# A change to a kernel

A Trainium2 kernel in Tile. Each change is traced through the code before it is run; then its result is given, and at the end why.

## The inputs

From the reference program:

~~~python
D_MODEL = 1024
BATCH = 1
SEQ = 1024
DEPTH = 2
GRID_W = 64
CTX_LEN = 256
EPS = 1e-6
MLA_HEADS = 8
MLA_NOPE = 64
MLA_ROPE = 32
MLA_V = 64
MLA_Q_RANK = 384
MLA_KV_RANK = 256
MLA_SCALE = (MLA_NOPE + MLA_ROPE) ** -0.5
ROPE_BASE = 10000.0
Q_BLOCK = 128
CM_CHUNK = 128
CM_GROUPS = 4
CM_GROUP_DIM = 128
CM_WIDTH = CM_GROUPS * CM_GROUP_DIM
GLA_HEADS = 4
GLA_DK = 128
GLA_DV = 256
GLA_GATE_RANK = 16
GLA_TAU = 16.0
GLA_CHUNK = 64
D_FF = 4 * D_MODEL
E_Q = MLA_Q_RANK
E_KV = E_Q + MLA_KV_RANK
E_R = E_KV + MLA_ROPE
E_U = E_R + CM_WIDTH
EVEN_IN = E_U + CM_WIDTH
EVEN_MIX = MLA_HEADS * MLA_V + CM_WIDTH
O_K = GLA_HEADS * GLA_DK
O_V = O_K + GLA_HEADS * GLA_DV
O_ZF = O_V + GLA_GATE_RANK
O_ZB = O_ZF + GLA_GATE_RANK
O_Q = O_ZB + GLA_HEADS * GLA_DK
ODD_MIX = GLA_HEADS * GLA_DV
ODD_IN = O_Q + ODD_MIX
N_EVEN = (DEPTH + 1) // 2
N_ODD = DEPTH // 2
kernel_name = "hybrid_mla_chunkmlp_gla_dit"
F32 = jnp.float32
_first_inputs = setup_inputs
~~~

The reference program's inputs, by name, type and shape:

~~~text
x: float32 [1, 1024, 1024]
c: float32 [1, 1024]
ctx: float32 [1, 256, 1024]
c_ctx: float32 [1024]
ada_w: float32 [2, 1024, 6144]
ada_b: float32 [2, 6144]
norm1_g: float32 [2, 1024]
norm2_g: float32 [2, 1024]
mlp_w1: float32 [2, 1024, 4096]
mlp_w2: float32 [2, 4096, 1024]
ev_w_in: float32 [1, 1024, 1696]
ev_q_norm: float32 [1, 384]
ev_w_uq: float32 [1, 384, 768]
ev_kv_norm: float32 [1, 256]
ev_w_ukv: float32 [1, 256, 1024]
ev_cm_norm: float32 [1, 128]
ev_cm_ws: float32 [1, 4, 128, 128]
ev_cm_bs: float32 [1, 4, 128]
ev_w_out: float32 [1, 1024, 1024]
od_w_in: float32 [1, 1024, 3104]
od_w_gf: float32 [1, 16, 512]
od_b_gf: float32 [1, 512]
od_w_gb: float32 [1, 16, 512]
od_b_gb: float32 [1, 512]
od_o_norm: float32 [1, 256]
od_w_out: float32 [1, 1024, 1024]
final_g: float32 [1024]
~~~

## The kernel

This version passes the check below. Parts that the changes do not touch are left out, as marked.

~~~python
from contextlib import ExitStack
import concourse.bass as bass
import concourse.tile as tile
from concourse import mybir
from concourse.masks import make_identity
from concourse._compat import with_exitstack
F32 = mybir.dt.float32
F32R = mybir.dt.float32r
U8 = mybir.dt.uint8
AF = mybir.ActivationFunctionType
ALU = mybir.AluOpType
AX = mybir.AxisListType
P = 128
D = 1024
ND = D // P
SEQ = 1024
CTX = 256
TOK = SEQ + CTX
EPS = 1e-6
TCS = ((0, 512), (512, 512), (1024, 256))
HEADS = 8
MLA_SCALE = 96.0 ** -0.5
NFF = 32
GH = 4
TAU_INV = 1.0 / 16.0
DK_SCALE = 128.0 ** -0.5
V_N1, V_N2, V_ADAB = 0, 16, 32
V_QN = V_ADAB + 2 * 48
V_KVN = V_QN + 3
V_CM = V_KVN + 2
V_BGF = V_CM + 1
V_BGB = V_BGF + 4
V_ON = V_BGB + 4
V_FG = V_ON + 2
NV = V_FG + 8
NSLOT = 43
ORDER = "taxtaxctaxtawyctawywwyww"
NTMP = 9
VPRE = (8, 9, 0, 1, 2, 3)
VSIDE = ((4, 5), (6, 7))
CATS = 4
PREP = "135789abcd"
class Later:
    def __init__(self):
        self.q = []
    def add(self, delay, fn):
        self.q.append([delay, fn])
    def tick(self):
        for e in self.q:
            e[0] -= 1
        ready = [e for e in self.q if e[0] <= 0]
        self.q = [e for e in self.q if e[0] > 0]
        for e in ready:
            e[1]()
    def flush(self):
        while self.q:
            self.tick()
@with_exitstack
def kernel_body(
    ctx: ExitStack,
    tc: tile.TileContext,
    xT: bass.AP,
    cvec: bass.AP,
    adaT: bass.AP,
# ... lines 65 to 80 left out
):
    nc = tc.nc
    uid = [0]
    def nm(s):
        uid[0] += 1
        return f"{s}{uid[0]}"
    cst = ctx.enter_context(tc.tile_pool(name="cst", bufs=1))
    sp = ctx.enter_context(tc.tile_pool(name="slots", bufs=NSLOT))
    tp = ctx.enter_context(tc.tile_pool(name="temps", bufs=NTMP))
    sm = ctx.enter_context(tc.tile_pool(name="small", bufs=8))
    dr = ctx.enter_context(tc.tile_pool(name="scratch", bufs=1, space=bass.MemoryType.DRAM))
    raws = ctx.enter_context(tc.tile_pool(name="raws", bufs=3))
    banks = ctx.enter_context(tc.tile_pool(name="banks", bufs=8, space=bass.MemoryType.PSUM))
    def const(shape, dt=F32, n="c"):
        n = nm(n)
        return cst.tile(shape, dt, name=n, tag=n)
    def slot(shape, dt=F32, n="s"):
        return sp.tile([P] + shape, dt, name=nm(n), tag="s")
    def tmp(shape, dt=F32, n="t"):
        return tp.tile([P] + shape, dt, name=nm(n), tag="t")
    def small(w, n="m"):
        return sm.tile([P, w], F32, name=nm(n), tag="m%d" % w)
    def bank(shape, n="b"):
        return banks.tile([P] + shape, F32, name=nm(n), tag="b")
    def f(ap):
        return ap.bitcast(F32)
    cat = dr.tile([8, P, TOK], F32, name="cat", tag="cat")
    xsp = dr.tile([ND, P, SEQ], F32, name="xsp", tag="xsp")
    vsp = dr.tile([GH, 10, P, 256], F32, name="vsp", tag="vsp")
    rsp = dr.tile([8, P, SEQ], F32, name="rsp", tag="rsp")
    gsp = dr.tile([GH, 2, P, TOK], F32, name="gsp", tag="gsp")
    def rounded(eng, dst, src):
        if eng is nc.scalar:
            eng.copy(dst, src)
        else:
            eng.tensor_scalar(dst, src, 1.0, 1.0, op0=ALU.mult, op1=ALU.mult)
    def split(dst, src, hi=None, lo=None):
        rounded(hi or nc.scalar, dst[0], src)
        (lo or nc.vector).tensor_sub(dst[1], src, f(dst[0]))
    def split_w(raw, n=1024, hi=None, lo=None):
        w = slot([n], F32R, n="whi"), slot([n], F32R, n="wlo")
        split(w, raw, hi, lo)
        return w
    def load_w(src, n=1024):
        raw = raws.tile([P, n], F32, name=nm("raw"), tag="raw")
        nc.sync.dma_start(raw, src)
        return split_w(raw, n)
    class Weights:
        def __init__(self, depth=2):
            self.todo, self.got, self.depth = [], [], depth
        def add(self, *thunks):
            self.todo += thunks
        def fill(self, n):
            while self.todo and len(self.got) < n:
                self.got.append(self.todo.pop(0)())
        def take(self, depth=None):
            self.fill(1 + (self.depth if depth is None else depth))
            return self.got.pop(0)
    def mm3(ps, a, b, start, stop):
        (ah, al), (bh, bl) = a, b
        nc.tensor.matmul(ps, lhsT=ah, rhs=bh, start=start, stop=False)
        nc.tensor.matmul(ps, lhsT=ah, rhs=bl, start=False, stop=False)
        nc.tensor.matmul(ps, lhsT=al, rhs=bh, start=False, stop=stop)
    def gemm_k(outs, h, ks=range(ND), nk=ND):
        for k in ks:
            cs = slice(k * P, (k + 1) * P)
            for ps, (hi, lo) in outs:
                mm3(ps, (hi[:, cs], lo[:, cs]), h[k], k == 0, k == nk - 1)
    def gemm(ps, w, h, nk=ND):
        gemm_k([(ps, w)], h, range(nk), nk)
    def sumsq(acc, xa, n, add=None):
        if acc is None:
            acc = tmp([n], n="acc")
            nc.scalar.activation(acc, xa, AF.Square)
        else:
            sq = tmp([n], n="sq")
            nc.scalar.activation(sq, xa, AF.Square)
            (add or nc.vector).tensor_add(acc, acc, sq)
        return acc
    def rstd_begin(acc, n, dim):
        nb = n // P
        ps = bank([512])[:, :nb]
        for b in range(nb):
            nc.tensor.matmul(ps[:, b:b + 1], lhsT=acc[:, b * P:(b + 1) * P], rhs=ones[:, 0:1], start=True, stop=True)
        y = small(4, n="rs")[:, :nb]
        nc.vector.tensor_scalar(y, ps, 1.0 / dim, EPS, op0=ALU.mult, op1=ALU.add)
        nc.gpsimd.tensor_tensor(y, y, mhalf[:, :nb], op=ALU.pow)
        nc.vector.tensor_mul(acc.rearrange("p (b t) -> p b t", t=P),
                             ident.rearrange("p (o t) -> p o t", o=1).to_broadcast([P, nb, P]),
                             y.rearrange("p (b o) -> p b o", o=1).to_broadcast([P, nb, P]))
        return acc, n
    def rstd_end(begun, keep=False):
        acc, n = begun
        ps = bank([512])[:, :n]
        nc.tensor.matmul(ps, lhsT=ones[:, :P], rhs=acc, start=True, stop=True)
        if keep:
            return ps
        y = tmp([n], n="rstd")
        nc.scalar.copy(y, ps)
        return y
    def rstd_of(acc, n, dim, keep=False):
        return rstd_end(rstd_begin(acc, n, dim), keep)
    def small_rstd(y, ss, dim):
        nc.gpsimd.tensor_scalar(y, ss, 1.0 / dim, EPS, op0=ALU.mult, op1=ALU.add)
        nc.gpsimd.tensor_tensor(y, y, mhalf[:, :y.shape[1]], op=ALU.pow)
    def new_acts(nk, n):
        out = []
        for k in range(nk):
            if n == 512:
                t = slot([2, n], F32R, n="h")
                out.append((t[:, 0], t[:, 1]))
            else:
                if k % 2 == 0:
                    t = slot([2, 2, n], F32R, n="h")
                out.append((t[:, k % 2, 0], t[:, k % 2, 1]))
        return out
    def norm_hi(x, y, ab, d, dst, n):
        a, b = ab
        t = tmp([n], n="xn")
        nc.vector.scalar_tensor_tensor(t, x, a[:, d:d + 1], y, op0=ALU.mult, op1=ALU.mult)
        nc.scalar.activation(dst[0], t, AF.Identity, bias=b[:, d:d + 1])
        def lo():
            nc.vector.scalar_tensor_tensor(dst[1], t, b[:, d:d + 1], f(dst[0]), op0=ALU.add, op1=ALU.subtract)
        return lo
    def apply_norm(x, y, ab, d, dst, n):
        norm_hi(x, y, ab, d, dst, n)()
    class Acts(list):
        tiles = ()
    def load_x(src, t0, n):
        out = Acts()
        out.tiles = []
        per = 1024 // n
        for d in range(0, ND, per):
            t = slot([per, n], n="x")
            nc.sync.dma_start(t, src[d:d + per, :, t0:t0 + n].rearrange("d p t -> p d t"))
            out += [t[:, i] for i in range(per)]
            out.tiles.append(t)
        return out
    mods = {}
    def mod(l, part, w):
        if (l, part, w) not in mods:
            mods[l, part, w] = const([P, ND], n="mod")
        return mods[l, part, w]
    def ada_tile(l, part, d):
        t = slot([D], n="ada")
        nc.sync.dma_start(t, adaT[l, part * ND + d])
        return t
    def ada_dot(t, l, part, w, d):
        j = slot([D], n="adaj")
        nc.gpsimd.tensor_mul(j, t, sc[w])
        nc.scalar.activation(j, j, AF.Copy, accum_out=mod(l, part, w)[:, d:d + 1])
    def ada_end(l, part, w, d0=0, d1=ND):
        m = mod(l, part, w)[:, d0:d1]
        c0 = V_ADAB + l * 48 + part * ND
        nc.vector.tensor_add(m, m, vec[:, c0 + d0:c0 + d1])
        if part in (1, 4):
            g0 = (V_N1 if part == 1 else V_N2) + l * ND
            nc.vector.scalar_tensor_tensor(m, m, 1.0, vec[:, g0 + d0:g0 + d1], op0=ALU.add, op1=ALU.mult)
    def ada_reduce(t, l, part, w, d):
        j = slot([D], n="adaj")
        nc.vector.tensor_tensor_reduce(j, t, sc[w], scale=1.0, scalar=0.0, op0=ALU.mult, op1=ALU.add,
                                       accum_out=mod(l, part, w)[:, d:d + 1])
    def ada(l, part, which):
        for d in range(ND):
            t = ada_tile(l, part, d)
            for w in which:
                (ada_dot if w == which[-1] else ada_reduce)(t, l, part, w, d)
            yield
        for w in which:
            ada_end(l, part, w)
    def run(gen, n=None):
        for _ in gen:
            if n is not None:
                n -= 1
                if n <= 0:
                    return
    def chain(*gens):
        for g in gens:
            yield from g
    sc = []
    def condition(i):
        t = slot([D], n="sc")
        nc.sync.dma_start(t, cvec[i:i + 1, :].to_broadcast([P, D]))
        sc.append(t)
        return lambda: nc.scalar.activation(t, t, AF.Silu)
    vec = const([P, NV], n="vec")
    nc.sync.dma_start(vec, vecs)
    ones = const([P, 256], n="ones")
    nc.vector.memset(ones, 1.0)
    mhalf = const([P, 8], n="mhalf")
    nc.vector.memset(mhalf, -0.5)
    ident = const([P, P], n="ident")
    make_identity(nc, ident)
    wq, wk = {}, {}
    def k_weights(j):
        raw = tmp([256], n="wkr")
        nc.sync.dma_start(raw, ev_ukvk[j])
        wk[j] = tmp([2, 256], F32R, n="wk")
        split((wk[j][:, 0], wk[j][:, 1]), raw)
    def q_weights(h):
        raw = tmp([384], n="wqr")
        nc.sync.dma_start(raw, ev_uq[h])
        wq[h] = slot([2, 384], F32R, n="wq")
        split((wq[h][:, 0], wq[h][:, 1]), raw)
    def even_proj():
        later = Later()
        xs = [load_x(xT, *TCS[0]), None, None]
        accs = [None] * 3
        ys = [None] * 3
        hs = [new_acts(ND, 512), None, None]
        wu = []
        pus = {}
        us = {}
        gb = const([P, ND], n="gb")
        ab, g0 = V_ADAB + ND, V_N1
        nc.vector.scalar_tensor_tensor(gb, vec[:, ab:ab + ND], 1.0, vec[:, g0:g0 + ND], op0=ALU.add, op1=ALU.mult)
        tiles = {}
        raw_u = {}
        def fetch(k):
            tiles[k] = {p: ada_tile(0, p, k) for p in (1, 0)}
            if k % 2 == 0:
                raw_u[k] = slot([1024], n="raw")
                nc.sync.dma_start(raw_u[k], ev_wu[k // 2])
        def u_weights(k):
            w = split_w(raw_u.pop(k), lo=nc.vector if k == 2 else nc.gpsimd)
            for e in range(2):
                wu.append((w[0][:, e * 512:(e + 1) * 512], w[1][:, e * 512:(e + 1) * 512]))
        def first_mods(k):
            for p in (1, 0):
                ada_reduce(tiles[k][p], 0, p, 0, k)
                m = mod(0, p, 0)[:, k:k + 1]
                if p == 1:
                    nc.scalar.activation(m, m, AF.Identity, scale=vec[:, V_N1 + k:V_N1 + k + 1], bias=gb[:, k:k + 1])
                else:
                    nc.scalar.activation(m, m, AF.Identity, bias=vec[:, V_ADAB + k:V_ADAB + k + 1])
        js = {}
        def ctx_mul(k):
            for p in (1, 0):
                js[p, k] = slot([D], n="adaj")
                nc.gpsimd.tensor_mul(js[p, k], tiles[k][p], sc[1])
            del tiles[k]
        def ctx_sum(k):
            for p in (1, 0):
                j = js.pop((p, k))
                nc.scalar.activation(j, j, AF.Copy, accum_out=mod(0, p, 1)[:, k:k + 1])
        def u_norm(i, k):
            w = 0 if i < 2 else 1
            return norm_hi(xs[i][k], ys[i], (mod(0, 1, w), mod(0, 0, w)), k, hs[i][k], TCS[i][1])
        def u_step(i, k):
            n = TCS[i][1]
            if k == 0:
                pus[i] = [bank([512])[:, :n] for _ in range(4)]
            for q, (a, b) in enumerate(((0, 0), (1, 0), (0, 1))):
                for g in range(4):
                    nc.tensor.matmul(pus[i][g], lhsT=wu[k][a][:, g * P:(g + 1) * P], rhs=hs[i][k][b],
                                     start=k == 0 and q == 0, stop=k == ND - 1 and q == 2)
        def u_out(i):
            n = TCS[i][1]
            per = 1024 // n
            for g in range(4):
                if g % per == 0:
                    t = slot([per, n], n="u")
                us[i, g] = t[:, g % per]
                us[i, g, "t"] = t
                nc.scalar.activation(us[i, g], pus[i][g], AF.Gelu_apprx_tanh)
        def v_weights(half):
            return [load_w(ev_win[half * 2 + j]) for j in range(2)]
        SP, PE, ACT = mybir.EngineType.SP, mybir.EngineType.PE, mybir.EngineType.Activation
# ... lines 349 to 351 left out
        for d in range(ND):
            accs[0] = sumsq(accs[0], xs[0][d], 512)
        begun = rstd_begin(accs[0], 512, D)
        silu()
        fetch(0)
# ... lines 357 to 362 left out
        lo()
        xs[1] = load_x(xT, *TCS[1])
        fetch(2)
        LAGU, CTXP, STAT = 4, 5, 2
        for k in range(ND + LAGU):
# ... lines 368 to 378 left out
            if k == 0:
                for d in range(ND):
                    accs[1] = sumsq(accs[1], xs[1][d], 512, nc.gpsimd)
            if k == STAT:
                begun = rstd_begin(accs[1], 512, D)
                hs[1] = new_acts(ND, 512)
            if k == 2:
                silu()
# ... lines 387 to 403 left out
                u_out(0)
        for k in range(CTXP, ND):
            for p in (1, 0):
                ada_reduce(tiles[k][p], 0, p, 1, k)
        u_out(1)
        tiles.clear()
        in_order.close()
        xs[0] = xs[1] = None
        xs[2] = load_x(xT, *TCS[2])
        for p in (1, 0):
            ada_end(0, p, 1)
        wsT = slot([4, P], n="wsT")
        nc.sync.dma_start(wsT, cm_wsT.rearrange("g s t -> s g t"))
        bsb = slot([4, P], n="bsb")
        nc.sync.dma_start(bsb, cm_bs.rearrange("(o g) t -> o (g t)", o=1).to_broadcast([P, 512]))
        def v_block(half, b, wv):
            i, o = divmod(b, 4)
            ps = bank([512])[:, :256]
            bs = slice(o * P, (o + 1) * P)
            for k in range(ND):
                hh, hl = hs[i][k]
                cs = slice((k % 4) * 256, (k % 4) * 256 + 256)
                wk = wv[k // 4]
                mm3(ps, (hh[:, bs], hl[:, bs]), (wk[0][:, cs], wk[1][:, cs]), k == 0, k == ND - 1)
            vg = tmp([2, P], n="vg")
            nc.scalar.activation(vg.rearrange("p g c -> p (g c)"), ps, AF.Gelu_apprx_tanh)
            sq = tmp([2, P], n="vsq")
            nc.vector.tensor_mul(sq, vg, vg)
            ms, y = small(2), small(2)
            nc.vector.reduce_sum(ms, sq, axis=AX.X)
            small_rstd(y, ms, 128)
            for g in range(2):
                nc.vector.tensor_scalar_mul(vg[:, g], vg[:, g], y[:, g:g + 1])
            def mix():
                pm = bank([512])[:, :256]
                for g in range(2):
                    nc.tensor.matmul(pm[:, g * P:(g + 1) * P], lhsT=vg[:, g], rhs=wsT[:, half * 2 + g],
                                     start=True, stop=True)
                m = tmp([2, P], n="m")
                nc.vector.scalar_tensor_tensor(
                    m, pm.rearrange("p (g c) -> p g c", g=2), vec[:, V_CM:V_CM + 1],
                    bsb[:, half * 2:half * 2 + 2], op0=ALU.mult, op1=ALU.add)
                for g in range(2):
                    uv = us[i, half * 2 + g][:, bs]
                    nc.vector.tensor_mul(uv, uv, m[:, g])
            later.add(3, mix)
        def v_store(half, i):
            t0, n = TCS[i]
            g = half * 2
            if n == 512:
                nc.gpsimd.dma_start(cat[4 + g:6 + g, :, t0:t0 + n].rearrange("d p t -> p d t"), us[i, g, "t"])
            elif half == 1:
                nc.gpsimd.dma_start(cat[4:8, :, t0:t0 + n].rearrange("d p t -> p d t"), us[i, 0, "t"])
        bg = chain(*(ada(0, p, (0, 1)) for p in (2, 3, 4, 5)))
        for b in range(8):
            v_block(0, b, wv)
            if b > 2:
                run(bg, 1)
            if b == 2:
                for d in range(ND):
                    accs[2] = sumsq(accs[2], xs[2][d], 256)
                hs[2] = new_acts(ND, 256)
            later.tick()
            if b == 4:
                begun = rstd_begin(accs[2], 256, D)
            if b == 5:
                ys[2] = rstd_end(begun)
                for k in range(ND):
                    u_norm(2, k)()
        for k in range(ND):
            u_step(2, k)
        xs[2] = None
        wu.clear()
        u_out(2)
        later.tick()
        for b in (8, 9):
            v_block(0, b, wv)
            if b == 8:
                wv1 = v_weights(1)
            later.tick()
        for b in range(10):
            v_block(1, b, wv1)
            run(bg, 1)
            later.tick()
            if b == 2:
                v_store(0, 0)
                v_store(0, 1)
            if b == 7:
                lat_w = [load_w(ev_win[7 + j]) for j in range(3)]
        later.add(4, lambda: [v_store(1, i) for i in range(3)])
        lat = []
        for w0, nw, g0 in ((7, 2, V_KVN), (4, 3, V_QN)):
            ws = lat_w
            parts = []
            for i, (t0, n) in enumerate(TCS):
                pss = []
                acc = None
                for j in range(3):
                    ps = bank([512])[:, :n]
                    gemm(ps, ws[j], hs[i])
                    pss.append(ps)
                    if j < nw:
                        acc = sumsq(acc, ps, n)
                    else:
                        k_rope(ps, i, t0, n)
                    run(bg, 1)
                    later.tick()
                dst = new_acts(nw, n)
                parts.append(dst)
                begun = []
                def begin(acc=acc, n=n, nw=nw, begun=begun):
                    begun.append(rstd_begin(acc, n, nw * P))
                def norm(pss=pss, n=n, nw=nw, g0=g0, dst=dst, begun=begun):
                    y = rstd_end(begun[0])
                    for j in range(nw):
                        t = tmp([n], n="ln")
                        nc.vector.scalar_tensor_tensor(t, pss[j], vec[:, g0 + j:g0 + j + 1], y,
                                                       op0=ALU.mult, op1=ALU.mult)
                        split(dst[j], t)
                later.add(1, begin)
                later.add(2, norm)
                if i == 1 and w0 == 7:
                    lat_w = [load_w(ev_win[4 + j]) for j in range(3)]
                if i == 0 and w0 == 4:
                    wv = load_w(ev_ukvv)
                if i == 1 and w0 == 4:
                    k_weights(0)
                    q_weights(0)
            lat.append(parts)
        return lat, later, bg, wv
    ropes, krs = [], []
    plain = const([P, 2], n="plain")
    nc.vector.memset(plain, 1.0)
    nc.vector.memset(plain[96:128, 0:1], 0.0)
    nc.vector.memset(plain[32:64, 1:2], 0.0)
    def k_rope(ps, i, t0, n):
        t = tmp([n], n="kt")
        if i < 2:
            cs = slot([2, n], n="rope")
            nc.sync.dma_start(cs, rope[:, :, t0:t0 + n].rearrange("e p t -> p e t"))
            ropes.append(cs)
            nc.vector.tensor_mul(t[0:64], ps[0:64], cs[0:64, 1])
            nc.vector.tensor_mul(t[64:128], ps[64:128], cs[64:128, 0])
        else:
            nc.vector.tensor_scalar_mul(t[0:64], ps[0:64], plain[0:64, 1:2])
            nc.vector.tensor_scalar_mul(t[64:128], ps[64:128], plain[64:128, 0:1])
        s = tmp([n], n="ksh")
        for q in range(4):
            nc.scalar.copy(s[(q ^ 1) * 32:(q ^ 1) * 32 + 32], t[q * 32:q * 32 + 32])
# ... lines 553 to 555 left out
    def attention(lat, later, bg, wv, tail):
        ckvs, cqs = lat
        KT = []
        kc = slot([2, 2, 256], F32R, n="kc")
        for i, (t0, n) in enumerate(TCS):
            pair = []
            for e in range(2):
                t = slot([2, n], F32R, n="K") if n == 512 else kc[:, e]
                rows = slice(64, 128) if e == 0 else slice(0, 64)
                split((t[rows, 0], t[rows, 1]), krs[i][rows], nc.gpsimd, nc.gpsimd)
                pair.append(t)
            KT.append(pair)
        krs.clear()
        staged = {}
        def keys_gemm(j):
            if j not in wk:
                k_weights(j)
                yield
            w = wk.pop(j)
            staged[j] = []
            for i, (t0, n) in enumerate(TCS):
                ps = bank([512])[:, :n]
                gemm(ps, (w[:, 0], w[:, 1]), ckvs[i], 2)
# ... lines 579 to 582 left out
        def keys_put(j, e):
            rows = slice(64 * e, 64 * e + 64)
            for i in (2, 0, 1):
                kt = KT[i][e]
                split((kt[rows, 0], kt[rows, 1]), staged[j][i][rows], nc.gpsimd, nc.gpsimd)
            if e == 1:
                del staged[j]
        qs = {}
        def queries(h, i):
            w = wq[h]
            n = TCS[i][1]
            ps = bank([512])[:, :n]
            gemm(ps, (w[:, 0], w[:, 1]), cqs[i], 3)
# ... lines 596 to 603 left out
        V = {}
# ... lines 605 to 619 left out
        for b in VPRE:
            run(ks0, 2)
            values(b)
            if 0 not in put and len(staged.get(0, ())) == 3:
                keys_put(0, 0)
                put.append(0)
            run(bg, 2)
            later.tick()
        run(ks0)
        keys_put(0, 1)
        class Unit:
            def __init__(self, h, i, pr):
                self.h, self.i = h, i
                self.t0 = TCS[i][0] + pr * 256
                self.qc = [slice((pr * 2 + b) * P, (pr * 2 + b) * P + P) for b in range(2)]
                self.nk = 3 if i < 2 else 1
                self.s = {}
                self.p = []
            def s_mm(self, o, ci, b):
                e = self.h % 2
                q = qs[self.h, self.i]
                mm3(o, (q[:, 0, self.qc[b]], q[:, 1, self.qc[b]]), (KT[ci][e][:, 0], KT[ci][e][:, 1]), True, True)
            def bias(self, b):
                m = small(1)
                nc.vector.reduce_max(m, self.m[:, b], axis=AX.X)
                nc.vector.tensor_scalar_mul(m, m, -MLA_SCALE)
                self.nb.append(m)
            def score(self):
                n = self.nk
                self.m = sm.tile([P, 2, n], F32, name=nm("mx"), tag="mx")
# ... lines 650 to 668 left out
            def soft(self):
                pc = tmp([2, 256], n="pc")
                n = self.nk
                for b in range(2):
                    pl = None
                    if n > 1:
                        pl = raws.tile([P, 1024], F32, name=nm("p"), tag="raw") if b == 0 else slot([1024], n="p")
# ... lines 676 to 692 left out
            def turn(self):
                self.kts = list(range(10)) if self.nk > 1 else [8, 9]
                self.pts = []
                for g in range(len(self.kts) // 2):
                    tb = bank([2, 2, P])
                    for b in range(2):
                        for a in range(2):
                            kt = self.kts[2 * g + a]
                            p = self.p[b][kt // 8]
                            o = kt % 8 * P
# ... lines 703 to 709 left out
            def weigh(self):
                h = self.h
                av = bank([512])[:, :256]
                ng = len(self.kts) // 2
                for g in range(ng):
                    for a in range(2):
                        for s in range(2):
                            nc.tensor.matmul(av, lhsT=V[self.kts[2 * g + a]][:, h], rhs=self.pts[g][:, a, s],
                                             start=(g == 0 and a == 0 and s == 0),
                                             stop=(g == ng - 1 and a == 1 and s == 1))
                    self.pts[g] = None
                    yield
# ... lines 722 to 725 left out
                r0 = (h % 2) * 64
                nc.gpsimd.dma_start(cat[h // 2, r0:r0 + 64, self.t0:self.t0 + 256], o[0:64])
                yield
        units = []
# ... lines 730 to 732 left out
        def side(k):
            h, i, pr = units[k]
            for b in VSIDE[k] if k < len(VSIDE) else ():
                yield lambda b=b: values(b)
            if k + 1 < len(units) and units[k + 1][:2] not in qs:
                yield lambda: queries(*units[k + 1][:2])
            if k % 5 == 2 and h + 1 < HEADS:
                yield lambda: q_weights(h + 1)
            if k % 10 == 0 and h > 0:
                yield lambda: keys_put(h // 2, 1)
            if k % 10 == 5 and h // 2 + 1 < 4:
                side.keys = keys_gemm(h // 2 + 1)
                yield lambda: run(side.keys, 1)
            if k % 10 in (6, 7, 8) and h // 2 + 1 < 4:
                yield lambda: run(side.keys, 1)
            if k % 10 == 8 and h // 2 + 1 < 4:
                yield lambda: keys_put(h // 2 + 1, 0)
        later.flush()
        run(bg)
        queries(*units[0][:2])
        yield
        LAG = 2
        steps = {}
        none = iter(())
        for k in range(len(units) + LAG):
            if k < len(units):
                u = Unit(*units[k])
                steps[k] = dict(a=u.score(), x=u.soft(), t=u.turn(), w=u.weigh(), c=side(k))
            else:
                steps[k] = dict(c=(lambda: run(tail, 1) for _ in range(CATS)))
            now, old, last = steps.get(k, {}), steps.get(k - 1, {}), steps.pop(k - LAG, {})
            gens = dict(a=now.get("a", none), y=now.get("x", none), x=old.get("x", none), c=now.get("c", none),
                        t=last.get("t", none), w=last.get("w", none))
            for x in ORDER:
                step = next(gens[x], None)
                if x == "c" and step:
                    step()
            for x in "cxtw":
# ... lines 771 to 773 left out
    class Norm:
        def __init__(self, xs, accs, tcs, ab):
            self.xs, self.accs, self.tcs, self.ab = xs, accs, tcs, ab
            self.y, self.hs, self.d = {}, {}, {}
        def begin(self, i):
            self.y[i] = rstd_begin(self.accs[i], self.tcs[i][1], D)
        def end(self, i):
            self.y[i] = rstd_end(self.y[i], True)
            self.d[i] = 0
        def apply(self, i, upto):
            n = self.tcs[i][1]
            if i not in self.hs:
                self.hs[i] = new_acts(ND, n)
            while self.d[i] < upto:
                d = self.d[i]
                apply_norm(self.xs[i][d], self.y[i], self.ab[i], d, self.hs[i][d], n)
                self.d[i] += 1
    def load_mixed(tcs, kts, order, hs, late=()):
        W.fill(1)
        for i in order:
            hs[i] = new_acts(ND, tcs[i][1])
        for some in ([k for k in kts if k not in late], late):
            for i in order:
                t0, n = tcs[i]
                for k in some:
                    t = tmp([n], n="cat")
                    nc.sync.dma_start(t, cat[k, :, t0:t0 + n])
                    split(hs[i][k], t)
                    yield
    def out_proj(tcs, kts, gate, xsrc, order, ab, hs, load):
        xs = [None] * len(tcs)
        W.fill(2)
        run(load)
        accs = [None] * len(tcs)
        norm = Norm(xs, accs, tcs, ab)
        def block(w, d, i):
            n = tcs[i][1]
            ps = bank([512])[:, :n]
            for k in kts:
                ks = slice(k * P, (k + 1) * P)
                mm3(ps, (w[0][:, ks], w[1][:, ks]), hs[i][k], k == kts[0], k == kts[-1])
            x = xs[i][d]
            nc.vector.scalar_tensor_tensor(x, ps, gate[i][:, d:d + 1], x, op0=ALU.mult, op1=ALU.add)
            accs[i] = sumsq(accs[i], x, n)
        for d in range(ND - 2):
            w = W.take()
            if d == 0:
                for i in order:
                    xs[i] = load_x(xsrc, *tcs[i])
            for i in order:
                block(w, d, i)
        ws = [W.take(), W.take()]
        for o, i in enumerate(order):
            for e in range(2):
                block(ws[e], ND - 2 + e, i)
                if o > 0:
                    (norm.end if e else norm.begin)(order[o - 1])
                if o > 1:
                    norm.apply(order[0], 4 * (e + 1))
            hs[i] = None
        return norm
    def first_gemm(norm, order, ws, out, mid):
        last = order[-1]
        for o, i in enumerate(order):
            n = norm.tcs[i][1]
            pss = [bank([512])[:, :n] for _ in ws]
            for k in range(ND):
                norm.apply(i, k + 1)
                if o == 0 and k == 4:
                    norm.begin(last)
                if o == 0 and k == 7:
                    norm.end(last)
                gemm_k(list(zip(pss, ws)), norm.hs[i], [k])
            if o == 0:
                mid()
            for j, ps in enumerate(pss):
                out(j, i, ps)
        return norm.hs
    def mlp(l, norm, order, gate, bg, ab, parts=None, done=None):
        nch = NFF // 2
        tcs, xs = norm.tcs, norm.xs
        whole = [(i, 0, tcs[i][1]) for i in order]
        parts = parts or whole
        name = lambda p: p[0] if parts is whole else parts.index(p)
        accs = [None] * 3
        after = Norm(xs, accs, tcs, ab)
        if parts is not whole:
            after = Norm([[x[:, p[1]:p[2]] for x in xs[p[0]]] for p in parts], accs,
                         [(0, p[2] - p[1]) for p in parts], ab)
        hs = None
        for c in range(nch):
            hid = [[None] * 2 for _ in tcs]
            hc = {}
            def act(j, i, ps):
                n = tcs[i][1]
                r = tmp([n], n="relu")
                nc.scalar.activation(r, ps, AF.Relu)
                if n == 512:
                    t = slot([2, n], F32R, n="hid")
                else:
                    if i not in hc:
                        hc[i] = slot([2, 2, n], F32R, n="hid")
                    t = hc[i][:, j]
# ... lines 877 to 879 left out
            if c == 0:
                ws = [W.take(0), W.take(0)]
                hs = first_gemm(norm, order, ws, act, lambda: W.fill(2))
                ws = None
            else:
                for j in range(2):
                    w = W.take()
                    for i in order:
                        ps = bank([512])[:, :tcs[i][1]]
                        gemm(ps, w, hs[i])
                        act(j, i, ps)
                w = None
            if c == nch - 1:
                hs = norm.hs = None
            wb = [W.take(1), W.take(1)]
            last = c == nch - 1
            for o, p in enumerate(parts if last else whole):
                i, lo, hi = p
                n = hi - lo
                key = name(p) if last else None
                before = name(parts[o - 1]) if last and o else None
                for d in range(ND):
                    ps = bank([512])[:, :n]
                    ds = slice(d * P, (d + 1) * P)
                    for j in range(2):
                        mm3(ps, (wb[j][0][:, ds], wb[j][1][:, ds]), [h[:, lo:hi] for h in hid[i][j]], j == 0, j == 1)
                    x = xs[i][d][:, lo:hi]
                    nc.vector.scalar_tensor_tensor(x, ps, gate[i][:, d:d + 1], x, op0=ALU.mult, op1=ALU.add)
                    if last:
                        accs[key] = sumsq(accs[key], x, n, nc.gpsimd if d < 4 else nc.vector)
                        if o > 0 and d == 4:
                            after.begin(before)
                        if o > 0 and d == 7:
                            after.end(before)
                        if o > 1:
                            if done:
                                done(after, 0, d)
                            else:
                                after.apply(order[0], d + 1)
                if o == 0:
                    W.fill(2)
                run(bg, 2)
        run(bg)
        return after
    def gla_prep(ks, qs):
        H = {}
# ... lines 926 to 973 left out
    def gla(prep, H):
# ... lines 975 to 981 left out
        later = Later()
        def heavy(hd):
            h = H.pop(hd)
            V = h["V"]
# ... lines 986 to 1004 left out
            def a_mm(b):
                bs = slice(b * P, (b + 1) * P)
                if b % 2 == 0:
                    pas[b // 2] = bank([2, 2, P])
                pa = pas[b // 2][:, b % 2]
                for d in range(2):
                    for e in range(2):
                        es = slice(b * P + e * 64, b * P + e * 64 + 64)
                        nc.tensor.matmul(pa[e * 64:e * 64 + 64, d], lhsT=h[d]["k"][:, es], rhs=h[d]["q"][e][:, b],
                                         start=True, stop=True)
            def a_out(b):
                pa, a2 = pas.pop(b // 2), at[:, b:b + 2]
                nc.vector.tensor_mul(a2, pa[:, :, 0], dbl)
                nc.vector.copy_predicated(a2, low.bitcast(U8), pa[:, :, 1])
# ... lines 1019 to 1025 left out
            S = [[slot([4, 256], n="S") for _ in range(2)] for _ in range(2)]
# ... lines 1027 to 1062 left out
            def scale(i):
                for j in range(4):
                    nc.vector.tensor_scalar_mul(o_sb[i][:, j], o_sb[i][:, j], y[:, i * 4 + j:i * 4 + j + 1])
            def store(c):
                r = slot([2, 512], n="rr")
                nc.sync.dma_start(r, rsp[hd * 2 + c].rearrange("p (i t) -> p i t", i=2))
                for i in range(2):
                    tb = bank([4, P])
                    for j in range(4):
                        nc.tensor.transpose(tb[:, j], o_sb[i][:, j, c * P:(c + 1) * P], ident)
                    nc.vector.scalar_tensor_tensor(r[:, i], tb.rearrange("p j t -> p (j t)"),
                                                   vec[:, V_ON + c:V_ON + c + 1], r[:, i], op0=ALU.mult, op1=ALU.mult)
                nc.gpsimd.dma_start(cat[hd * 2 + c, :, 0:SEQ], r.rearrange("p i t -> p (i t)"))
# ... lines 1076 to 1086 left out
        later.flush()
    def odd_proj(norm, order):
        zs = [None] * 3
        ks, qs = {}, {}
        held = {}
        xs = norm.xs
        def put(dst, hd, i, ps, act, scale=1.0):
            n = TCS[i][1]
            per = 1024 // n
            key = id(dst), i, hd // per
            if key not in held:
                held[key] = slot([per, n], n="kq")
            dst[hd, i] = held[key][:, hd % per]
            if act:
                nc.scalar.activation(dst[hd, i], ps, AF.Copy, scale=scale)
            else:
                nc.vector.tensor_scalar_mul(dst[hd, i], ps, scale)
        def out(j, i, ps):
            if j == 1:
                return put(ks, 0, i, ps, True)
            z = slot([TCS[i][1]], F32R, n="z")
            nc.scalar.copy(z[0:96], ps[0:96])
            nc.vector.tensor_sub(z[64:96], ps[64:96], f(z[64:96]))
            zs[i] = z
        ws = [W.take(0), W.take(0)]
        hs = first_gemm(norm, order, ws, out, lambda: W.fill(1))
        ws = None
        for i in range(2):
            t0, n = TCS[i]
            for j, t in enumerate(xs[i].tiles):
                nc.gpsimd.dma_start(xsp[2 * j:2 * j + 2, :, t0:t0 + n].rearrange("d p t -> p d t"), t)
        xs[:] = []
        wgr = slot([2, 512], n="wgr")
        nc.vector.memset(wgr, 0.0)
# ... lines 1121 to 1126 left out
        def gates():
            for hd in range(GH):
                for d in range(2):
                    b0 = (V_BGF, V_BGB)[d] + hd
                    bcol = vec[:, b0:b0 + 1]
                    for i, (t0, n) in enumerate(TCS):
                        ps = bank([512])[:, :n]
                        nc.tensor.matmul(ps, lhsT=wg[0:96, d, hd * P:(hd + 1) * P], rhs=zs[i][0:96],
# ... lines 1135 to 1140 left out
                        g = tmp([n], n="ls")
                        nc.vector.tensor_scalar(g, ps, bcol, 0.0, op0=ALU.add, op1=ALU.min)
                        nc.vector.tensor_sub(g, g, l)
                        st = -1 if d else 1
                        w = P if i < 2 else CTX
                        c = tmp([n], n="cum")
                        for b in range(0, n, w):
                            nc.vector.tensor_tensor_scan(c[:, b:b + w][:, ::st], ones[:, :w], g[:, b:b + w][:, ::st],
                                                         0.0, op0=ALU.mult, op1=ALU.add)
                        nc.gpsimd.dma_start(gsp[hd, d, :, t0:t0 + n], c)
                        yield
        jobs = [(ks, hd, TCS, 1.0) for hd in range(1, 4)] + [(qs, hd, TCS[:2], DK_SCALE) for hd in range(4)]
        for dst, hd, tcs, scale in jobs:
            w = W.take()
            for i, (t0, n) in enumerate(tcs):
                ps = bank([512])[:, :n]
                gemm(ps, w, hs[i])
                put(dst, hd, i, ps, (hd + i) % 2, scale)
        bg2 = gates()
        for qt in range(4):
            wv = [W.take(1), W.take(1)]
            for b in range(10):
                i, o = divmod(b, 4)
                ps = bank([512])[:, :256]
                for k in range(ND):
                    hh, hl = hs[i][k]
                    bs = slice(o * P, (o + 1) * P)
                    cs = slice((k % 4) * 256, (k % 4) * 256 + 256)
# ... lines 1169 to 1176 left out
                if b in (3, 7, 9):
                    nc.gpsimd.dma_start(vsp[qt, i * 4:b + 1].rearrange("b p c -> p b c"), t[:, :o + 1])
                run(bg2, 1)
                if b == 6:
                    W.fill(2)
            wv = None
        hs[2] = None
        prep, H = gla_prep(ks, qs)
        first = prep(0)
        for j in range(8):
            w = W.take(1)
            t = slot([2, 512], n="r")
            for i in range(2):
                ps = bank([512])
                gemm(ps, w, hs[i])
                nc.scalar.activation(t[:, i], ps, AF.Silu)
                run(bg2, 1)
                if j >= 3:
                    run(first, 1)
            nc.gpsimd.dma_start(rsp[j], t.rearrange("p i t -> p (i t)"))
        run(bg2)
        run(first)
        return prep, H
    O3, O2 = (0, 2, 1), (0, 1)
    W = Weights()
    ff = lambda l: [lambda l=l, c=c, j=j, w=w: load_w(w[l, c * 2 + j])
                    for c in range(NFF // 2) for w in (w1, w2) for j in range(2)]
    W.add(*[lambda d=d: load_w(ev_wout[d]) for d in range(ND)], *ff(0))
    W.add(*[lambda j=j: load_w(od_win[j]) for j in
            [8, *range(8)] + [17 + t for t in range(8)] + [9 + t for t in range(8)]])
    W.add(*[lambda d=d: load_w(od_wout[d]) for d in range(ND)], *ff(1))
    mixed = [None] * 3
    kts = (4, 5, 6, 7, 0, 1, 2, 3)
    load = load_mixed(TCS, kts, O3, mixed, (3,))
    att = attention(*even_proj(), load)
    next(att)
    sc.clear()
    run(att)
    att = None
    both = lambda l, p: [mod(l, p, w) for w in (0, 0, 1)]
    mods2 = lambda l, p: list(zip(both(l, p + 1), both(l, p)))
    norm = out_proj(TCS, kts, both(0, 2), xT, O3, mods2(0, 3), mixed, load)
    condition(0)()
    condition(1)()
    bg = chain(*(ada(1, p, (0, 1) if p < 2 else (0,)) for p in range(6)))
    norm = mlp(0, norm, O3, both(0, 5), bg, mods2(1, 0))
    gla(*odd_proj(norm, O3))
    mixed, kts = [None] * 2, tuple(range(8))
    load = load_mixed(TCS[:2], kts, O2, mixed)
    norm = out_proj(TCS[:2], kts, both(1, 2), xsp, O2, mods2(1, 3), mixed, load)
    outs = {}
    def finish(norm, i, d):
        t0, t1 = ((0, 512), (512, 768), (768, 1024))[i]
        n = t1 - t0
        if d % 2 == 0:
            outs[i] = slot([2, n], n="fin")
        t, x, g = outs[i], norm.xs[i][d], vec[:, V_FG + d:V_FG + d + 1]
        nc.vector.scalar_tensor_tensor(t[:, d % 2], x, g, norm.y[i], op0=ALU.mult, op1=ALU.mult)
        if d % 2:
            nc.sync.dma_start(outT[(d - 1) * P:(d + 1) * P, t0:t1].rearrange("(d p) t -> p d t", p=P), t)
    norm = mlp(1, norm, O2, both(1, 5), iter(()), None, [(0, 0, 512), (1, 0, 256), (1, 256, 512)], finish)
    norm.begin(2)
    for d in range(ND):
        finish(norm, 1, d)
    norm.end(2)
    for d in range(ND):
        finish(norm, 2, d)
def _rope_tables(np):
    inv = np.float32(10000.0) ** (-np.arange(0, 16, 2, dtype=np.float32) / np.float32(16))
    r = np.repeat(np.arange(16, dtype=np.float32), 64)
    c = np.tile(np.arange(64, dtype=np.float32), 16)
    ar, ac = r[:, None] * inv, c[:, None] * inv
    ang = np.concatenate([ar, ar, ac, ac], axis=-1).T
    sign = np.where((np.arange(32) // 8) % 2 == 0, -1.0, 1.0).astype(np.float32)[:, None]
    cs = np.ones((32, TOK), np.float32)
    sn = np.zeros((32, TOK), np.float32)
    cs[:, :SEQ] = np.cos(ang)
# ... lines 1254 to 1256 left out
def _layout(np, i):
    def blocks(w):
        k, n = w.shape
        return w.reshape(k // P, P, n // P, P).transpose(2, 1, 0, 3).reshape(n // P, P, k)
    def cols(v):
        return v.reshape(-1, P).T
    def tok_blocks(w, width):
        k, n = w.shape
        a = w.reshape(2, 4, P, n // width, width).transpose(3, 0, 2, 1, 4)
        return a.reshape(-1, P, 4 * width)
    a = {}
    a["xT"] = np.concatenate([i["x"][0].T, i["ctx"][0].T], axis=1).reshape(ND, P, TOK)
    a["cvec"] = np.concatenate([i["c"], i["c_ctx"][None]], axis=0)
    a["adaT"] = i["ada_w"].transpose(0, 2, 1).reshape(2, 48, P, D)
    a["vecs"] = np.concatenate([cols(i[n]) for n in (
        "norm1_g", "norm2_g", "ada_b", "ev_q_norm", "ev_kv_norm", "ev_cm_norm", "od_b_gf", "od_b_gb",
        "od_o_norm", "final_g")], axis=1)
    a["w1"] = np.stack([blocks(w) for w in i["mlp_w1"]])
    a["w2"] = i["mlp_w2"].reshape(2, NFF, P, D)
    w = i["ev_w_in"][0]
    perm = np.arange(32) ^ 8
    kr = w[:, 640:672]
    kr = np.concatenate([kr, kr[:, perm]] * 2, axis=1)
    a["ev_wu"] = w[:, 672:1184].reshape(4, 2, P, 512).transpose(0, 2, 1, 3).reshape(4, P, 1024)
    a["ev_win"] = np.concatenate([
        tok_blocks(w[:, 1184:1696], 256), blocks(w[:, :384]), blocks(w[:, 384:640]),
        blocks(kr)], axis=0)
    uq = i["ev_w_uq"][0].reshape(384, HEADS, 96)
    nope, rp = uq[..., :64], np.concatenate([uq[..., 64:], uq[..., 64:][..., perm]], axis=-1)
    uqh = [np.concatenate([nope[:, h], rp[:, h]] if h % 2 == 0 else [rp[:, h], nope[:, h]], axis=1)
           for h in range(HEADS)]
    a["ev_uq"] = np.stack([blocks(u)[0] for u in uqh])
# ... lines 1289 to 1296 left out
    a["od_win"] = np.concatenate([
        blocks(w[:, :512]), blocks(w[:, 1568:2080]), blocks(np.concatenate([z] * 4, axis=1)),
        blocks(w[:, 2080:3104]), tok_blocks(w[:, 512:1536], 256)], axis=0)
    a["od_wg"] = np.concatenate([i["od_w_gf"], i["od_w_gb"]], axis=0)
    a["od_wout"] = blocks(i["od_w_out"][0])
    a["rope"] = _rope_tables(np)
    return a
_ORDER = ["xT", "cvec", "adaT", "vecs", "w1", "w2", "ev_wu", "ev_win", "ev_uq", "ev_ukvk", "ev_ukvv", "cm_wsT", "cm_bs",
          "ev_wout", "od_win", "od_wg", "od_wout", "rope"]
def kernel(**inputs):
# ... lines 1307 to 1314 left out
    for name in _ORDER:
        a = _np.ascontiguousarray(laid[name])
        arrays[f"in_{name}"] = a
        args.append(nc.dram_tensor(f"in_{name}", a.shape, _mybir.dt.from_np(a.dtype), kind="ExternalInput").ap())
    args.append(nc.dram_tensor("outT", (D, SEQ), F32, kind="ExternalOutput").ap())
# ... lines 1320 to 1324 left out
~~~

## The check

Each version is built for the chip and then run in the instruction-level simulator with its race detector on. The run must end, and the outputs must be finite and agree with the reference within bounds. A version can fail by a data race, a semaphore race, a deadlock, NaN or inf, wrong values, a read of memory that it has not written, or a refusal by the build. The simulator fills memory that was never written with NaN and refuses most reads of bytes that still belong to an earlier tile. Tile gives a tile its slot at its first write; tiles of one tag take their slots in the order in which the code first writes them, while other ready work may be reordered; a deadlock over slots is found when the kernel is built.

## Change 1, to the kernel above

~~~diff
--- before.py
+++ after.py
@@ -33,6 +33,11 @@
 V_ON = V_BGB + 4
 V_FG = V_ON + 2
 NV = V_FG + 8
+CS = 4
+VD = 3
+VSQ = 1
+BG0 = 2
+CP = 0
 NSLOT = 43
 ORDER = "taxtaxctaxtawyctawywwyww"
 NTMP = 9
@@ -245,6 +250,7 @@
             t = ada_tile(l, part, d)
             for w in which:
                 (ada_dot if w == which[-1] else ada_reduce)(t, l, part, w, d)
+            t = None
             yield
         for w in which:
             ada_end(l, part, w)
@@ -428,9 +434,13 @@
             vg = tmp([2, P], n="vg")
             nc.scalar.activation(vg.rearrange("p g c -> p (g c)"), ps, AF.Gelu_apprx_tanh)
             sq = tmp([2, P], n="vsq")
-            nc.vector.tensor_mul(sq, vg, vg)
             ms, y = small(2), small(2)
-            nc.vector.reduce_sum(ms, sq, axis=AX.X)
+            if VSQ:
+                for g in range(2):
+                    nc.scalar.activation(sq[:, g], vg[:, g], AF.Square, accum_out=ms[:, g:g + 1])
+            else:
+                nc.vector.tensor_mul(sq, vg, vg)
+                nc.vector.reduce_sum(ms, sq, axis=AX.X)
             small_rstd(y, ms, 128)
             for g in range(2):
                 nc.vector.tensor_scalar_mul(vg[:, g], vg[:, g], y[:, g:g + 1])
@@ -446,7 +456,7 @@
                 for g in range(2):
                     uv = us[i, half * 2 + g][:, bs]
                     nc.vector.tensor_mul(uv, uv, m[:, g])
-            later.add(3, mix)
+            later.add(VD, mix)
         def v_store(half, i):
             t0, n = TCS[i]
             g = half * 2
@@ -454,19 +464,20 @@
                 nc.gpsimd.dma_start(cat[4 + g:6 + g, :, t0:t0 + n].rearrange("d p t -> p d t"), us[i, g, "t"])
             elif half == 1:
                 nc.gpsimd.dma_start(cat[4:8, :, t0:t0 + n].rearrange("d p t -> p d t"), us[i, 0, "t"])
-        bg = chain(*(ada(0, p, (0, 1)) for p in (2, 3, 4, 5)))
+        bg = ada(0, 2, (0, 1))
         for b in range(8):
             v_block(0, b, wv)
-            if b > 2:
+            if b > BG0:
                 run(bg, 1)
-            if b == 2:
-                for d in range(ND):
-                    accs[2] = sumsq(accs[2], xs[2][d], 256)
+            if b < 4:
+                for d in (2 * b, 2 * b + 1):
+                    accs[2] = sumsq(accs[2], xs[2][d], 256, nc.gpsimd if CP else None)
+            if b == 3:
                 hs[2] = new_acts(ND, 256)
             later.tick()
-            if b == 4:
+            if b == CS:
                 begun = rstd_begin(accs[2], 256, D)
-            if b == 5:
+            if b == CS + 1:
                 ys[2] = rstd_end(begun)
                 for k in range(ND):
                     u_norm(2, k)()
@@ -800,7 +811,7 @@
                     nc.sync.dma_start(t, cat[k, :, t0:t0 + n])
                     split(hs[i][k], t)
                     yield
-    def out_proj(tcs, kts, gate, xsrc, order, ab, hs, load):
+    def out_proj(tcs, kts, gate, xsrc, order, ab, hs, load, bg):
         xs = [None] * len(tcs)
         W.fill(2)
         run(load)
@@ -822,6 +833,10 @@
                     xs[i] = load_x(xsrc, *tcs[i])
             for i in order:
                 block(w, d, i)
+                if d > 0:
+                    run(bg, 1)
+            w = None
+        run(bg)
         ws = [W.take(), W.take()]
         for o, i in enumerate(order):
             for e in range(2):
@@ -1215,15 +1230,15 @@
     att = None
     both = lambda l, p: [mod(l, p, w) for w in (0, 0, 1)]
     mods2 = lambda l, p: list(zip(both(l, p + 1), both(l, p)))
-    norm = out_proj(TCS, kts, both(0, 2), xT, O3, mods2(0, 3), mixed, load)
     condition(0)()
     condition(1)()
-    bg = chain(*(ada(1, p, (0, 1) if p < 2 else (0,)) for p in range(6)))
+    norm = out_proj(TCS, kts, both(0, 2), xT, O3, mods2(0, 3), mixed, load, chain(ada(0, 3, (0, 1)), ada(0, 4, (0, 1))))
+    bg = chain(ada(0, 5, (0, 1)), *(ada(1, p, (0, 1) if p < 2 else (0,)) for p in range(6)))
     norm = mlp(0, norm, O3, both(0, 5), bg, mods2(1, 0))
     gla(*odd_proj(norm, O3))
     mixed, kts = [None] * 2, tuple(range(8))
     load = load_mixed(TCS[:2], kts, O2, mixed)
-    norm = out_proj(TCS[:2], kts, both(1, 2), xsp, O2, mods2(1, 3), mixed, load)
+    norm = out_proj(TCS[:2], kts, both(1, 2), xsp, O2, mods2(1, 3), mixed, load, iter(()))
     outs = {}
     def finish(norm, i, d):
         t0, t1 = ((0, 512), (512, 768), (768, 1024))[i]
~~~

### Trace

1. The diff, hunk by hunk.
   - New constants `CS = 4`, `VD = 3`, `VSQ = 1`, `BG0 = 2`, `CP = 0`.
   - `ada`: `t = None` before each `yield` (tag `s`).
   - `v_block`: Square and row sum move to ScalarE, writing `sq[:, g]` (tag `t`) and `ms[:, g:g + 1]` (tag `m2`).
   - `later.add(VD, mix)`: the delay is now a name.
   - `bg` in `even_proj` shrinks from parts 2, 3, 4, 5 to part 2. The sums of squares for the context are spread over b = 0..3, and `hs[2]` is created at b = 3.
   - `out_proj` gains `bg`, steps it after blocks with d > 0, drops `w`, and drains `bg` before the last two weights.
   - The driver calls `condition` before the first `out_proj`, gives it parts 3 and 4 of layer 0, and places `ada(0, 5, (0, 1))` at the head of the `bg` passed to `mlp`. The second `out_proj` gets an empty iterator.

2. `VSQ` path. Who writes `ms` before `small_rstd(y, ms, 128)` reads it? For g = 0 and g = 1, `accum_out=ms[:, g:g + 1]` writes columns 0 and 1, so both columns of `small(2)` are filled. The input `vg[:, g]` is SBUF fp32, [128, 128], written by the Gelu just before. The Trainium skill's ScalarE tables page says the accumulator output adds fp32 results along the free dim, which is the sum that `reduce_sum` gave. ScalarE to GpSimd goes through SBUF, and Tile supplies the waits. Closed.

3. `accs[2]`, tag `t`, nine slots. At b = 0, d = 0 makes `acc` and d = 1 makes one `sq`. At b = 3, d = 6 and 7 finish, so all eight d are summed before `rstd_begin` at b == 4. A `mix` added at b fires at the third tick, that of b + 2, so at most three `vg` live together. With `acc`, a `vsq`, an `m` and a `sq` that is seven of nine. At b = 5, `y` and one `xn` come in while the begun `acc` ends; the count stays below nine. `CP = 0` gives `add=None`, hence VectorE. `hs[2]` exists from b = 3, and `u_norm(2, k)` first writes it at b = 5. Closed.

4. `bg` of part 2. Steps at b = 3..7 make five, and `v_block(1, ...)` adds ten, so the eight yields and `ada_end(0, 2, w)` are done there; `attention` also has `run(bg)` before its first `yield`. `sc.clear()` comes after that `next(att)`. `both(0, 2)`, the gate of `out_proj`, is therefore written. Closed by that drain.

5. `sc` for parts 3 and 4. Does the generator still find `sc[0]` and `sc[1]` after `sc.clear()`? `condition(0)()` and `condition(1)()` now precede `out_proj`; each appends a new slot and applies Silu. `ada` looks up `sc[w]` only when it runs. The order is right: index 0 is `cvec[0:1]` and index 1 is `cvec[1:2]`. Closed.

6. Progress inside `out_proj`. For d = 1..5 and three chunks, `run(bg, 1)` steps 15 times; the chain has 16 yields plus the ends. `run(bg)` then finishes part 4 and its `ada_end` before `ws = [W.take(), W.take()]`. The first reader of parts 3 and 4 is `norm.apply(order[0], ...)` under `o > 1`, which is later. For the second `out_proj`, `iter(())` ends at once. Closed.

7. Slots in the first `out_proj` (43 of tag `s`). `mixed` holds 8 + 8 + 4 = 20, the `x` tiles 4 + 4 + 2 = 10, three weight pairs 6, `sc` 2: 38 in all. One `ada` step adds `t` and two `adaj`, 41. The current weight's last matmuls stand before the next `take` refills. At the end the last matmuls that read `hs[0]`, at o = 0, return eight before `norm.apply` asks for `new_acts`. No cycle shows.

8. Part 5. Who writes `mod(0, 5, w)` before it is read? Formerly the `bg` of `even_proj` did, drained in `attention`. Now only `bg = chain(ada(0, 5, (0, 1)), ...)` does, and that generator is handed to `mlp` unstarted. `both(0, 5)` in the call merely makes the `const([P, ND])` tiles; it writes nothing.

9. Trip c = 0 in `mlp`, order (0, 2, 1). `first_gemm` runs with `mid` = `W.fill(2)`, which loads weights only. Then `wb = [W.take(1), W.take(1)]`. Then o = 0, i = 0, d = 0..7 issues `nc.vector.scalar_tensor_tensor(x, ps, gate[i][:, d:d + 1], x, ...)`. Here `gate[0]` is `mod(0, 5, 0)`. The only printed step of `bg` in this loop, `run(bg, 2)`, stands after the d loop. All eight columns are thus read with zero steps of `bg` taken.

10. Could another line close it? Lines 877 to 879 lie within `act` and are left out. Even one step per call there would give six before this point (two j by three chunks), while the bias-adding `ada_end(0, 5, w)` follows the eighth yield. No earlier line takes the (0, 5) tiles: `first_mods` uses parts 0 and 1, `ctx_sum` parts 0 and 1, and `out_proj` parts 3 and 4. Each such tile has its own tag in a pool with `bufs=1`, so no older write stands under it.

11. Later trips. After o = 0 two columns exist; o = 1, i = 2 reads eight columns of `mod(0, 5, 1)` with two written; o = 2 reads eight with four written; c = 1, o = 0 has six. At c = 1, o = 1 all eight columns exist, but `ada_end` has not yet added the bias. Tile's dependency tracking follows program order: the later writes wait for the earlier reads, and no semaphore brings the value forward. The VectorE read carries no producer at all.

12. Weighing. Steps 2 to 7 leave no fault. Step 9 is certain on every schedule: the first down-projection of the first MLP reads a gate tile that nothing has written. If it ran on, the NaN fill would spread into `x`, but the read of unwritten bytes comes first. The forecast is a failure by a read of memory never written, with NaN as the neighbouring description of the same fault.

Verdict before the run: it reads memory that it has not written, or goes out of bounds (chance of passing: 3 in 100).

### Result

The version deadlocked.

~~~text
DeadlockException: Deadlock detected!
Tile raw2051_9757 (needed by I-9758, InstDMACopy from kernel.py::131) is waiting for a slot of tag 'raw' of pool 'raws' (bufs=3); all of that tag's slots are held by raw2017_9490, raw2029_9589, raw2040_9687.
Tile adaj1984_9320 (needed by I-9321, InstCustomDveAnt from kernel.py::246) is waiting for a slot of tag 's' of pool 'slots' (bufs=43); all of that tag's slots are held by ada1983_9318, h1819_8438, h1820_8439, h1821_8440, h1822_8441, h1823_8442, h1824_8443, h1825_8444, h1826_8445, h1861_8602, h1862_8603, h1863_8604, h1864_8605, h1878_8699, h1879_8700, h1880_8701, h1881_8702, h1882_8703, h1883_8704, h1884_8705, h1885_8706, hid1957_9140, hid1968_9238, sc1661_7490, sc1662_7493, whi1947_9047, whi1959_9146, whi1970_9244, whi1981_9314, wlo1948_9048, wlo1960_9147, wlo1971_9245, wlo1982_9315, x1689_75 [cut]
Tile b2009_9460 (needed by I-9461, InstMatmult from kernel.py::146) is waiting for a slot of tag 'b' of pool 'banks' (bufs=8); all of that tag's slots are held by b1995_9380, b1996_9388, b2003_9412, b2004_9420, b2005_9428, b2006_9436, b2007_9444, b2008_9452.
If the tiles on a line above must be live at the same time, raise bufs= for their tag or give some of them another tag.
  line 1335, in kernel: with _tile.TileContext(nc) as tc:
~~~

## Trying a fix

Steps 8 to 10 found the move of part 5, but not the deadlock. In trip c = 1, `adaj1984` belongs to column 6 of part 5; `b1995` and `b1996` await columns 6 and 7; `b2009` awaits those banks, and `hid1957` awaits its matmuls. Part 5 must finish before `mlp`; `out_proj` already drains there.

~~~diff
--- before.py
+++ after.py
@@ -1233,6 +1233,6 @@
     condition(0)()
     condition(1)()
-    norm = out_proj(TCS, kts, both(0, 2), xT, O3, mods2(0, 3), mixed, load, chain(ada(0, 3, (0, 1)), ada(0, 4, (0, 1))))
-    bg = chain(ada(0, 5, (0, 1)), *(ada(1, p, (0, 1) if p < 2 else (0,)) for p in range(6)))
+    norm = out_proj(TCS, kts, both(0, 2), xT, O3, mods2(0, 3), mixed, load, chain(*(ada(0, p, (0, 1)) for p in (3, 4, 5))))
+    bg = chain(*(ada(1, p, (0, 1) if p < 2 else (0,)) for p in range(6)))
     norm = mlp(0, norm, O3, both(0, 5), bg, mods2(1, 0))
     gla(*odd_proj(norm, O3))
~~~

`run(bg)` in `out_proj` now writes all eight part 5 columns and their bias before `mlp` reads them, so no gate read waits on a step of its own trip. The added steps fall in the drain: 20 activations, 10 `x` tiles, 2 `sc`, up to 6 weight slots and 3 for a step make 41 of 43. `mlp` gets its former background list back. A numerical or scheduling fault hidden behind the build's refusal is the remaining risk. Chance of passing: 90 in 100.

The patched version passed the check.

The pass confirms that part 5, finished by `run(bg)` in `out_proj`, no longer holds up the updates in `mlp`; the patched version was not run on a chip. The patch cures the fault for the check. It gives up the change's overlap of part 5 with `mlp` and puts its eight steps into the drain, while parts 3 and 4 stay where the change put them. The try's "must finish before `mlp`" is stricter than needed: each part 5 tile need only be complete before the first gate update that reads it, and `first_gemm` comes before those updates. `VSQ` and the other hunks passed together, none proven alone.

## Why change 1 failed

The deciding rule is the check's: tiles of one tag are first written in the order of the code, and a deadlock over their slots is found when the kernel is built. Before the change, `run(bg)` in `attention` finished all four parts, so no gate update in `mlp` waited for an `ada` step of that loop.

On a chip. The build stops while the instructions are being ordered, so no program exists and nothing reaches a chip.

The trace in hindsight. Steps 8 to 10 found the right move but not the deadlock, and step 12 drew the wrong failure from it: "the read of unwritten bytes comes first". That read happens only in a program that has been built, and no step tested whether the build could order the instructions of `mlp`.

Step 7 counted slots in `out_proj` alone ("No cycle shows"); no step counted them in `mlp`. There 20 slots of `h`, 10 of `x`, 2 of `sc` and 8 of weights leave 3. With the last chunk's two `hid` tiles and one `ada` tile nothing is left for `adaj`.

Step 11 closes with "The VectorE read carries no producer at all". That holds for the read of step 9, but it is false for o = 1 and o = 2 of trip c = 1: all eight `ada` steps write ahead of the first, and `ada_end` ahead of the second. The step did not ask what the o = 1 and o = 2 reads wait for: columns 6 and 7, then `ada_end`, behind a slot that only the matmuls of o = 2 can free.

The read before writing at c = 0 is a real fault in the code, masked here by the refusal; no run shows it. The patched version does not have it, since part 5 is complete before `mlp` begins.

To carry over. When a background generator is moved into the loop that reads its result, check that each read comes after the writes it needs, and count slots and banks at each step: a read that waits for the generator may hold what the generator needs. In the passing kernel the generator stepped in `mlp` writes only layer 1 tiles, which no gate update in that loop reads.
